# A change to a kernel

A Trainium2 kernel in raw Bass. Each change is traced through the code before it is run; then its result is given, and at the end why.

## The inputs

From the reference program:

~~~python
D_MODEL = 1024
BATCH = 1
SEQ = 1024
DEPTH = 2
GRID_W = 64
CTX_LEN = 256
Q_BLOCK = 128
ROPE_BASE = 10000.0
RMS_EPS = 1e-6
LN_EPS = 1e-5
MLA_HEADS = 8
MLA_Q_LORA = 384
MLA_KV_LORA = 256
MLA_NOPE = 64
MLA_ROPE = 32
MLA_V = 64
MLA_QK = MLA_NOPE + MLA_ROPE
MLA_SCALE = MLA_QK ** -0.5
HEAD_DIM = 64
GQA_HEADS = 8
GQA_KV_HEADS = 2
GQA_GROUP = GQA_HEADS // GQA_KV_HEADS
GQA_SCALE = HEAD_DIM ** -0.5
MIX_WIDTH = MLA_HEADS * MLA_V + GQA_HEADS * HEAD_DIM
IN_SPLITS = (MLA_Q_LORA,
             MLA_Q_LORA + MLA_KV_LORA,
             MLA_Q_LORA + MLA_KV_LORA + MLA_ROPE,
             MLA_Q_LORA + MLA_KV_LORA + MLA_ROPE + GQA_HEADS * HEAD_DIM,
             MLA_Q_LORA + MLA_KV_LORA + MLA_ROPE + (GQA_HEADS + GQA_KV_HEADS) * HEAD_DIM)
IN_COLS = MLA_Q_LORA + MLA_KV_LORA + MLA_ROPE + (GQA_HEADS + 2 * GQA_KV_HEADS) * HEAD_DIM
N_GROUPS = 4
EXPERTS_PER_GROUP = 8
N_EXPERTS = N_GROUPS * EXPERTS_PER_GROUP
TOP_K = 2
D_FF_EXPERT = 512
MOE_BLOCK = 128
def setup_inputs(seed: int = 0) -> dict:
    key = jax.random.key(seed)
    ks = jax.random.split(key, 26)
    f32 = jnp.float32
    L, D = DEPTH, D_MODEL
    def nrm(k, shape, scale):
        return jax.random.normal(k, shape, f32) * scale
    return {
        "x": nrm(ks[0], (BATCH, SEQ, D), 1.0),
        "c": nrm(ks[1], (BATCH, D), 1.0),
        "ctx": nrm(ks[2], (BATCH, CTX_LEN, D), 1.0),
        "c_ctx": nrm(ks[3], (D,), 1.0),
        "w_ada": nrm(ks[4], (L, D, 6 * D), D ** -0.5),
        "b_ada": nrm(ks[5], (L, 6 * D), 0.02),
        "w_in": nrm(ks[6], (L, D, IN_COLS), D ** -0.5),
        "g_q_a": 1.0 + nrm(ks[7], (L, MLA_Q_LORA), 0.02),
        "w_q_b": nrm(ks[8], (L, MLA_Q_LORA, MLA_HEADS * MLA_QK), MLA_Q_LORA ** -0.5),
        "g_kv_a": 1.0 + nrm(ks[9], (L, MLA_KV_LORA), 0.02),
        "w_kv_b": nrm(ks[10], (L, MLA_KV_LORA, MLA_HEADS * (MLA_NOPE + MLA_V)), MLA_KV_LORA ** -0.5),
        "g_gqa_q": 1.0 + nrm(ks[11], (L, HEAD_DIM), 0.02),
        "g_gqa_k": 1.0 + nrm(ks[12], (L, HEAD_DIM), 0.02),
        "w_o": nrm(ks[13], (L, MIX_WIDTH, D), MIX_WIDTH ** -0.5 * BETA),
        "ln1_g": 1.0 + nrm(ks[14], (L, D), 0.02),
        "ln1_b": nrm(ks[15], (L, D), 0.02),
        "w_router_grp": nrm(ks[16], (L, D, N_GROUPS), D ** -0.5),
        "b_router_grp": nrm(ks[17], (L, N_GROUPS), 0.01),
        "w_router_exp": nrm(ks[18], (L, D, N_EXPERTS), D ** -0.5),
        "b_router_exp": nrm(ks[19], (L, N_EXPERTS), 0.01),
        "w_gate": nrm(ks[20], (L, N_EXPERTS, D, D_FF_EXPERT), D ** -0.5),
        "w_up": nrm(ks[21], (L, N_EXPERTS, D, D_FF_EXPERT), D ** -0.5),
        "w_down": nrm(ks[22], (L, N_EXPERTS, D_FF_EXPERT, D), D_FF_EXPERT ** -0.5 * BETA),
        "ln2_g": 1.0 + nrm(ks[23], (L, D), 0.02),
        "ln2_b": nrm(ks[24], (L, D), 0.02),
    }
def setup_inputs(seed=0):
    import zlib
    import numpy as np
    out = dict(_drawn_inputs(seed))
    spreads = {}
    factors = {'ctx': 4.284,
     'g_q_a': 8.0,
     'g_kv_a': 8.0,
     'g_gqa_q': 8.0,
     'g_gqa_k': 8.0,
     'b_router_grp': 8.0,
     'b_router_exp': 6.266}
    for name, (base, spread) in spreads.items():
        noise = np.random.default_rng([zlib.crc32(name.encode()), seed]).standard_normal(out[name].shape)
        drawn = base * np.exp(spread * noise) if base else spread * noise
        out[name] = __import__('jax').numpy.asarray(drawn.astype(out[name].dtype))
    for name, factor in factors.items():
        out[name] = (out[name] * factor).astype(out[name].dtype)
    return out
~~~

## The kernel

This version passes the check below. Parts that the changes do not touch are left out, as marked.

~~~python
import numpy as np
import concourse.bass as bass
from concourse import mybir
from contextlib import ExitStack, contextmanager
F32 = mybir.dt.float32
I32 = mybir.dt.int32
F32R = mybir.dt.float32r
ALU = mybir.AluOpType
ACT = mybir.ActivationFunctionType
AX = mybir.AxisListType
P = 128
D = 1024
SEQ = 1024
CTX = 256
DEPTH = 2
KC = D // P
CT = CTX // P
LT = SEQ // P
NT = CT + LT
# ... lines 20 to 24 left out
QK = NOPE + ROPE
MLA_SCALE = QK ** -0.5
H_GQA, H_KV, HD = 8, 2, 64
# ... lines 28 to 34 left out
NGRP, PER, NE, TOPK, FF = 4, 8, 32, 2, 512
ALPHA = (2.0 * DEPTH) ** 0.25
# ... lines 37 to 39 left out
AD_N, AD_Q, AD_K, AD_BUF = 1024, 256, 2, 4
# ... lines 41 to 45 left out
        self.eng, self.sem, self.base, self.n = eng, sem, 0, 0
    def start(self, base):
        self.base, self.n = base, 0
# ... lines 49 to 52 left out
    def link(self, ins):
        self.eng.wait_ge(self.sem, self.step(ins) + 1)
@contextmanager
def semaphores(nc):
# ... lines 57 to 60 left out
            nc.sync.sem_inc(got[-1], start)
        return got[-1]
# ... lines 63 to 69 stand in the diff
    with ExitStack() as cx:
        new_semaphore = cx.enter_context(semaphores(nc))
        def sb(name, shape, dt=F32):
            return cx.enter_context(nc.sbuf_tensor(f"{name}{layer}", shape, dt))
        def sem(name, start=1):
            return new_semaphore(f"{name}{layer}", start)
# ... lines 76 to 82 left out
        xt = sb("xt", [P, D])
# ... lines 84 to 110 left out
        if first_layer:
# ... lines 112 to 115 left out
            adp = cx.enter_context(nc.psum_tensor(f"adp{layer}", [P, 512], F32))
            ad_full = [sem(f"ad_w_full{q}_", 0) for q in range(AD_BUF)]
# ... lines 118 to 123 stand in the diff
        z_full, z_out = sem("z_full"), sem("z_out")
        z_act, norm_in, norm_out, qa_ready = sem("z_act"), sem("norm_in"), sem("norm_out"), sem("qa_ready")
# ... lines 126 to 131 left out
        TG = 12
        NST = 7
        NPREP = 64 if first_layer else 128
        def ad_piece(step, q):
            at = step * AD_N
# ... lines 137 to 139 left out
        def _(sp):
# ... lines 141 to 161 left out
            if first_layer:
                sp.wait_ge(ad_out, AD_STEPS + 1)
                ada = S["ada"].rearrange("s (i j n) -> s i j n", j=4, n=AD_Q)
                for j in range(4):
                    sp.dma_start(ada[:, :, j, :], ad_row[32 * j:32 * j + 2, :, :]).then_inc(ad_stored, 16)
                sp.wait_ge(ad_stored, 65)
# ... lines 168 to 173 stand in the diff
                nc.gpsimd.memset(ad_silu[:, :, :], 0.0).then_inc(ad_clear, 1)
                nc.gpsimd.memset(ad_row[:, :, :], 0.0).then_inc(row_clear, 1)
                pool.wait_ge(row_clear, 2)
                bias = A["b_ada"].rearrange("l n -> (l n)").rearrange("(i j n) -> j i n", j=4, n=AD_Q)
                for j in range(4):
                    pool.dma_start(ad_row[32 * j:32 * j + 2, :, :], bias[j].partition_broadcast(2)).then_inc(ad_bias, 16)
# ... lines 180 to 182 left out
            with nc.allow_non_contiguous_dma(reason="a few thousand column entries"):
                if not first_layer:
                    for s in range(2):
                        for n, part in enumerate((0, 1)):
                            o = layer * 6 * D + part * D
                            pool.dma_start(mod[:, s, n, :], S["ada"][s, o:o + D].rearrange("(a p) -> p a", p=P)).then_inc(prep, 16)
                pool.dma_start(g_col[:, 0:3], A["g_q_a"][layer].rearrange("(a p) -> p a", p=P)).then_inc(prep, 16)
                pool.dma_start(g_col[:, 3:5], A["g_kv_a"][layer].rearrange("(a p) -> p a", p=P)).then_inc(prep, 16)
            pool.dma_start(r_a[:, 0, :], A["g_gqa_q"][layer].partition_broadcast(P)).then_inc(prep, 16)
            pool.dma_start(r_a[:, 1, :], A["g_gqa_k"][layer].partition_broadcast(P)).then_inc(prep, 16)
            def norm(t):
                pool.wait_ge(norm_in, t + 2)
                pool.wait_ge(act_step, 2 * t + 3)
                nc.gpsimd.tensor_tensor(ms[:, :], ms[:, :], C["eps"][:, 0:2 + G_ALL], ALU.add).then_inc(eps_added, 1)
# ... lines 197 to 204 stand in the diff
                        pool.wait_ge(ad_used, AD_BUF * (step - 1) + q + 2)
# ... lines 206 to 208 left out
                rows = S["xb"].rearrange("(b p) n -> p b n", p=P)
# ... lines 210 to 220 left out
        def _(act):
            def part_a1(t, g):
                act.wait_ge(t_full, g + 2)
                act.wait_ge(z_full, 3 * t + 1)
                for k in range(4):
                    ins = nc.scalar.activation(hT[:, k, :], tp[0][:, k, :], ACT.Identity,
                                               bias=modt[:, bass.ds(t, 1), 0, k:k + 1].rearrange("p a b -> p (a b)"),
                                               scale=modt[:, bass.ds(t, 1), 1, k:k + 1].rearrange("p a b -> p (a b)"))
                ins.then_inc(freed[0], 1)
            def load_x(t):
                if first_layer:
                    src = A["ctx"][0] if isinstance(t, int) and t < CT else A["x"][0]
                    at = t if isinstance(t, int) and t < CT else t - CT
                else:
# ... lines 235 to 240 stand in the diff
                act.wait_ge(z_act, t + 2)
                act.wait_ge(z_out, 2 * t + 2)
                nc.scalar.activation(junk[:, 0:QLORA], z[:, 0:QLORA], ACT.Square, scale=QLORA ** -0.5,
                                     accum_out=ms[:, 0:1]).then_inc(act_step, 1)
                act.wait_ge(act_step, 2 * t + 2)
                nc.scalar.activation(junk[:, 0:KVLORA], z[:, QLORA:Z_KR], ACT.Square, scale=KVLORA ** -0.5,
                                     accum_out=ms[:, 1:2]).then_inc(act_step, 1)
                act.wait_ge(norm_out, t + 2)
                nc.scalar.activation(qa[:, 0:3, :].rearrange("p a n -> p (a n)"), z[:, 0:QLORA], ACT.Copy,
                                     scale=rstd[:, 0:1])
                nc.scalar.activation(qa[:, 3:5, :].rearrange("p a n -> p (a n)"), z[:, QLORA:Z_KR], ACT.Copy,
                                     scale=rstd[:, 1:2]).then_inc(qa_ready, 1)
            def part_b1(t, g):
                act.wait_ge(t_full, g + 4)
                act.wait_ge(up_full, 4 * t + 1)
                nc.scalar.activation(qaT[:, 0:3, :], tp[0][:, 0:3, :], ACT.Copy).then_inc(freed[0], 1)
                for n in range(2):
                    act.wait_ge(up_full, 4 * t + n + 2)
                    nc.scalar.activation(q_tok[:, 4 * n:4 * n + 4, :], up[:, n, 0:4 * QK].rearrange("p (h d) -> p h d", h=4),
                                         ACT.Copy, scale=MLA_SCALE).then_inc(up_act, 1)
                act.wait_ge(up_full, 4 * t + 4)
                kv = up[:, 0, :].rearrange("p (h d) -> p h d", h=4)
                nc.scalar.activation(k_tok[:, 0:4, 0:NOPE], kv[:, :, 0:NOPE], ACT.Copy)
                act.wait_ge(q_stored, 16 * NST * t + 1)
                nc.scalar.activation(v[:, 0:4 * VD].rearrange("p (h d) -> p h d", h=4),
                                     kv[:, :, NOPE:NOPE + VD], ACT.Copy).then_inc(up_act, 1)
                act.wait_ge(dve_step, PRE + A2 + 6 + t * (A2 + B1) + 1)
                nc.scalar.activation(gq2[:, :, 0, :], g_tok[:, 0:H_GQA, :], ACT.Copy)
                nc.scalar.activation(gk2[:, 0, :, :, :], g_tok[:, H_GQA:G_ALL, :].unsqueeze(2).to_broadcast([P, H_KV, 2, HD]),
                                     ACT.Copy).then_inc(g_hi, 1)
            def part_b2(t, g):
                act.wait_ge(q_stored, 16 * NST * t + 1)
                for n, dst in enumerate((kT, kT, qT, qT)):
                    act.wait_ge(t_full, g + 5 + n + 1)
                    h0 = 4 * (n % 2)
                    nc.scalar.activation(dst[0][:, h0:h0 + 4, :], tp[n % 2][0:QK, :, :], ACT.Copy).then_inc(hi_done, 1)
                act.wait_ge(t_full, g + 10)
                nc.scalar.activation(gqT[:, 0:4, :], tp[0][:, :, :], ACT.Copy).then_inc(freed[0], 1)
                act.wait_ge(t_full, g + 12)
                nc.scalar.activation(gkT[:, 0:2, :], tp[0][:, 0:2, :], ACT.Copy).then_inc(freed[0], 1)
            if first_layer:
# ... lines 282 to 288 stand in the diff
                nc.scalar.activation(ad_silu[:, :, 0:2].rearrange("p a s -> p s a"), ad_c[:, :, :], ACT.Silu).then_inc(silu_done, 1)
                act.wait_ge(mod_taken, 2)
            else:
# ... lines 292 to 316 stand in the diff
            def turn(dst, src, heads, half, table, tile):
                w = 4 * half
                cos = table[:, bass.ds(tile, 1), 0, :].to_broadcast([P, heads, w])
                sin = table[:, bass.ds(tile, 1), 1, :].to_broadcast([P, heads, w])
# ... lines 321 to 329 left out
            def part_a1(t, g):
                dve.wait_ge(t_full, g + 3)
                dve.wait_ge(z_full, 3 * t + 1)
                for k in range(4, KC):
                    ins = nc.vector.tensor_scalar(hT[:, k, :], tp[1][:, k - 4, :],
                                                  modt[:, bass.ds(t, 1), 1, k:k + 1].rearrange("p a b -> p (a b)"),
# ... lines 336 to 346 stand in the diff
                dve.wait_ge(up_full, 4 * t + 5)
                kv = up[:, 1, :].rearrange("p (h d) -> p h d", h=4)
                nc.vector.tensor_copy(k_tok[:, 4:8, 0:NOPE], kv[:, :, 0:NOPE])
                dve.wait_ge(q_stored, 16 * NST * t + 1)
                nc.vector.tensor_copy(v[:, 4 * VD:8 * VD].rearrange("p (h d) -> p h d", h=4),
                                      kv[:, :, NOPE:NOPE + VD]).then_inc(up_dve, 1)
                ch.step(nc.vector.tensor_copy(v[:, 8 * VD:10 * VD], vg[:, :]))
                dve.wait_ge(g_hi, t + 2)
                ch.step(nc.vector.tensor_tensor(gq2[:, :, 1, :], g_tok[:, 0:H_GQA, :], gq2[:, :, 0, :].bitcast(F32), ALU.subtract))
                ch.step(nc.vector.tensor_tensor(gk2[:, 1, :, :, :], g_tok[:, H_GQA:G_ALL, :].unsqueeze(2).to_broadcast([P, H_KV, 2, HD]),
# ... lines 357 to 363 stand in the diff
                dve.wait_ge(z_out, 2 * t + 3)
                zg = z[:, Z_G:Z_V].rearrange("p (h d) -> p h d", d=HD)
                ch.link(nc.vector.scalar_tensor_tensor(sq[:, :, :], zg, 1.0 / HD, zg, ALU.mult, ALU.mult))
# ... lines 367 to 372 stand in the diff
                ch.link(nc.vector.tensor_tensor(gn[:, :, :], gn[:, :, :], g_row[:, :, :], ALU.mult))
            def part_b2(t, g):
                dve.wait_ge(q_stored, 16 * NST * t + 1)
                for n, dst in enumerate((kT, kT, qT, qT)):
# ... lines 377 to 380 left out
                dve.wait_ge(t_full, g + 11)
# ... lines 382 to 387 stand in the diff
                dve.wait_ge(ad_used, AD_BUF * (step + 1) + 1)
                row = ad_row[:, bass.ds(step, 1), :].rearrange("p a n -> p (a n)")
                nc.vector.tensor_tensor(row, adp[:, 0:AD_Q], row, ALU.add).then_inc(ad_out, 1)
            if first_layer:
# ... lines 392 to 402 left out
            ch.step(nc.vector.tensor_scalar(modt[:, :, 1, :], modt[:, :, 1, :], 1.0, None, ALU.add))
# ... lines 404 to 409 stand in the diff
                ch.step(nc.vector.tensor_scalar(w_q[:, k, :], w_q[:, k, :], g_col[:, k:k + 1], None, ALU.mult))
            for k in range(2):
                ch.step(nc.vector.tensor_scalar(w_kv[:, k, :], w_kv[:, k, :], g_col[:, 3 + k:4 + k], None, ALU.mult))
# ... lines 413 to 428 stand in the diff
            part_b2(NT - 1, 2 + TG * (NT - 1) - 2)
        @block.tensor
        def _(pe):
            ident = C["ident"]
# ... lines 433 to 439 stand in the diff
                        ins = nc.tensor.transpose(tp[b][:, k, :], xt[:, bass.ts(4 * b + k, P)], ident[:, :])
                    ins.then_inc(t_full, 1)
            def groups(jobs, taken, between=None):
                for n, job in enumerate(jobs):
# ... lines 444 to 464 left out
            def part_b1(t, taken):
                pe.wait_ge(qa_ready, t + 2)
                groups([[(qa[:, k, :], P) for k in range(3)], [(qa[:, k, :], P) for k in (3, 4)]], taken)
# ... lines 468 to 535 left out
def attention(nc, S, C, layer):
    G0 = H_MLA // 2
    first_layer = layer < DEPTH - 1
# ... lines 539 to 546 left out
    PT, QR, RC = 8, 5, P
# ... lines 548 to 586 left out
    with ExitStack() as cx:
        new_semaphore = cx.enter_context(semaphores(nc))
        def sb(n, shape, dt=F32):
            return cx.enter_context(nc.sbuf_tensor(f"at_{n}{layer}", shape, dt))
        def sem(n):
            return new_semaphore(f"at_{n}{layer}", 0)
# ... lines 593 to 608 left out
        k_loaded, g_loaded, v_loaded = [sem(f"k_loaded{s}") for s in range(2)], sem("g_loaded"), sem("v_loaded")
# ... lines 610 to 828 left out
        def _(dve):
# ... lines 830 to 846 left out
            def invert(u, pieces):
                for i in pieces:
# ... lines 849 to 852 left out
                    part = slice(i * RC, (i + 1) * RC)
# ... lines 854 to 878 left out
def norm_steps(nc, dve, ch, u, stats, mv, rs_wait, gain, bias, out, filler):
    for n in range(2):
        ch.step(nc.vector.bn_stats(stats[:, n, :], u[:, n * 512:(n + 1) * 512]))
    dve.wait_ge(ch.sem, ch.base + ch.n + 1)
    nc.vector.memset(filler, 0.0)
    rstd = rs_wait(nc.vector.bn_aggr(mv[:, :], stats[:, :, :]))
    ch.link(nc.vector.tensor_scalar(u[:, :], u[:, :], mv[:, 0:1], rstd, ALU.subtract, ALU.mult))
    ch.link(nc.vector.tensor_tensor(u[:, :], u[:, :], gain, ALU.mult))
    return nc.vector.tensor_tensor(out, u[:, :], bias, ALU.add)
def pool_rstd(nc, pool, C, mv, veps, rstd, mv_ready, eps_done, rstd_ready, t):
    pool.wait_ge(mv_ready, t + 2)
# ... lines 890 to 900 stand in the diff
            return cx.enter_context(nc.sbuf_tensor(f"mr_{n}_{name}", shape, F32))
        def sem(n, start=1):
            return new_semaphore(f"mr_{n}_{name}", start)
# ... lines 904 to 910 stand in the diff
        u = sb("u", [P, D])
        x1 = sb("x1", [P, D])
        h = sb("h", [P, D])
        hT = sb("hT", [P, KC, P])
        stats = sb("stats", [P, 2, 6])
        mv = sb("mv", [P, 2])
        veps = sb("veps", [P, 1])
        rstd = sb("rstd", [P, 1])
        filler = sb("filler", [P, 1])
# ... lines 920 to 922 left out
        w_loaded, v_loaded, o_loaded, x_loaded = sem("w_loaded"), sem("v_loaded", 0), sem("o_loaded"), sem("x_loaded")
        t_full, t_act, t_dve = sem("t_full"), sem("t_act"), sem("t_dve")
        o_taken = sem("o_taken")
        mix_full, r_full, steps = sem("mix_full"), sem("r_full"), sem("steps")
        mv_ready, eps_done, rstd_ready = sem("mv_ready"), sem("eps_done"), sem("rstd_ready")
# ... lines 928 to 933 stand in the diff
        def _(sp):
            def load(t):
                sp.dma_start(ot[:, :, :], S["o_s"][bass.ds(t + first, 1)].rearrange("a p c n -> p (a c) n")).then_inc(o_loaded, 16)
            load(0)
            sp.dma_start(w_o[:, :, :], A["w_o"][layer].rearrange("(a p) n -> p a n", p=P)).then_inc(w_loaded, 16)
            with sp.Fori(1, n_tiles) as t:
                sp.wait_ge(o_taken, t + 1)
# ... lines 941 to 951 stand in the diff
            pool.dma_start(b_r[:, NGRP:NR], A["b_router_exp"][layer].partition_broadcast(P)).then_inc(v_loaded, 16)
            with pool.Fori(0, n_tiles) as t:
                pool_rstd(nc, pool, C, mv, veps, rstd, mv_ready, eps_done, rstd_ready, t)
        @block.scalar
        def _(act):
            def take_o(t):
                act.wait_ge(o_loaded, 16 * (t + 1) + 1)
                act.wait_ge(mix_full, 2 * t + 1)
                nc.scalar.activation(oT[:, :, :], ot[:, :, :], ACT.Copy).then_inc(o_taken, 1)
            def take_h(t):
                act.wait_ge(t_full, 2 * t + 2)
# ... lines 963 to 969 stand in the diff
            def store(t):
                act.wait_ge(x1_ready, t + 2)
# ... lines 972 to 985 stand in the diff
        @block.tensor
        def _(pe):
            def groups(src, t_taken):
                for b in range(2):
                    pe.wait_ge(t_act if b == 0 else t_dve, t_taken + 1)
                    for k in range(4):
                        ins = nc.tensor.transpose(tp[b][:, k, :], src[:, bass.ts(4 * b + k, P)], C["ident"][:, :])
                    ins.then_inc(t_full, 1)
# ... lines 994 to 1000 stand in the diff
                                               start=(k == 0), stop=(k == KC - 1))
                    ins.then_inc(mix_full, 1)
            def route(t, taken):
                pe.wait_ge(h_ready, t + 2)
# ... lines 1005 to 1007 left out
                for k in range(KC):
# ... lines 1009 to 1016 stand in the diff
                route(t - 1, t - 1)
            route(n_tiles - 1, n_tiles - 1)
        @block.vector
        def _(dve):
            ch = Chain(dve, steps)
# ... lines 1022 to 1033 stand in the diff
                def rs(ins):
                    ins.then_inc(mv_ready, 1)
                    dve.wait_ge(mv_ready, t + 2)
# ... lines 1037 to 1061 stand in the diff
    nt = NT - t0
    nb = n_blocks(nt)
    MAXB = nt
    with ExitStack() as cx:
        new_semaphore = cx.enter_context(semaphores(nc))
        def sb(n, shape, dt=F32):
            return cx.enter_context(nc.sbuf_tensor(f"rt_{n}{layer}", shape, dt))
        def sem(n, start=1):
            return new_semaphore(f"rt_{n}{layer}", start)
# ... lines 1071 to 1100 left out
        LG = R["lg"][:, t0:NT, :]
# ... lines 1102 to 1123 left out
        def _(dve):
# ... lines 1125 to 1134 left out
            lg = LG[:, :, 0:NGRP]
# ... lines 1136 to 1159 left out
            ch.link(V.tensor_tensor(R["wt"][:, 0, 0:nt], m[:, :], pstar[:, :], ALU.mult))
            ch.link(V.tensor_tensor(R["wt"][:, 1, 0:nt], R["wt"][:, 0, 0:nt], e2[:, :], ALU.mult))
# ... lines 1162 to 1177 left out
                V.tensor_copy(R["idx"][:, k, 0:nt], dest[:, :]).then_inc(idx_ready, 1)
# ... lines 1179 to 1194 left out
def experts(nc, A, S, C, R, layer):
# ... lines 1196 to 1200 left out
    with ExitStack() as cx:
        new_semaphore = cx.enter_context(semaphores(nc))
        def sb(n, shape, dt=F32):
            return cx.enter_context(nc.sbuf_tensor(f"ex_{n}{layer}", shape, dt))
        def sem(n, start=1):
            return new_semaphore(f"ex_{n}{layer}", start)
# ... lines 1207 to 1210 left out
        xb = sb("xb", [P, 2, D])
# ... lines 1212 to 1224 left out
        x_loaded = [sem(f"x_loaded{u}", 0) for u in range(2)]
# ... lines 1226 to 1388 left out
def combine(nc, A, S, C, R, layer, out):
# ... lines 1390 to 1392 left out
    with ExitStack() as cx:
        new_semaphore = cx.enter_context(semaphores(nc))
        def sb(n, shape):
            return cx.enter_context(nc.sbuf_tensor(f"cb_{n}{layer}", shape, F32))
        def sem(n, start=1):
            return new_semaphore(f"cb_{n}{layer}", start)
        y = [sb(f"y{k}", [P, nt, D]) for k in range(TOPK)]
        bc = sb("bc", [P, 4, D])
        xt = sb("xt", [P, D])
        u = sb("u", [P, D])
        x2 = sb("x2", [P, D])
        stats = sb("stats", [P, 2, 6])
        mv = sb("mv", [P, 2])
        veps = sb("veps", [P, 1])
        rstd = sb("rstd", [P, 1])
        filler = sb("filler", [P, 1])
        gathered, w_loaded, x_loaded = [sem(f"gathered{t}", 0) for t in range(nt)], sem("w_loaded"), sem("x_loaded")
        steps, mv_ready, eps_done, rstd_ready = sem("steps"), sem("mv_ready"), sem("eps_done"), sem("rstd_ready")
        x_used, x2_ready, out_stored = sem("x_used"), sem("x2_ready"), sem("out_stored")
        block = cx.enter_context(nc.Block())
        STEPS = 7
        @block.gpsimd
        def _(pool):
            for t in range(nt):
                for k in range(TOPK):
                    pool.indirect_dma_start(y[k][:, t, :], None, S["xb"][:, :],
                                            bass.IndirectOffsetOnAxis(R["idx"][:, k, t:t + 1], 0),
                                            bounds_check=S["xb"].shape[0] - 1).then_inc(gathered[t], 16)
# ... lines 1421 to 1423 left out
        def _(sp):
            c0 = layer * 6 * D + 5 * D
# ... lines 1426 to 1438 left out
        def _(dve):
            ch = Chain(dve, steps)
            dve.wait_ge(w_loaded, 65)
            for gate, first, n in ((0, 0, CT), (1, CT, LT)):
# ... lines 1443 to 1445 left out
                for i in range(n):
# ... lines 1447 to 1458 left out
                    def rs(ins):
# ... lines 1460 to 1467 left out
def backbone(nc, A, consts, out, stop=None):
    S = {}
    def dram(name, shape):
        S[name] = nc.dram_tensor(name, shape, F32, kind="Internal").ap()
# ... lines 1472 to 1481 left out
    with ExitStack() as cx:
        C = {k: cx.enter_context(nc.sbuf_tensor(f"c_{k}", list(consts[k].shape), F32)) for k in CONSTS}
        C["dram"] = consts
        C["xb_zeroed"] = cx.enter_context(nc.semaphore("xb_zeroed"))
        R = {"lg": cx.enter_context(nc.sbuf_tensor("logits", [P, NT, NGRP + NE], F32)),
             "wt": cx.enter_context(nc.sbuf_tensor("weights", [P, TOPK, NT], F32)),
             "idx": cx.enter_context(nc.sbuf_tensor("slots", [P, TOPK, NT], I32)),
             "blk": cx.enter_context(nc.sbuf_tensor("blocks", [P, NB + 3], I32))}
        loaded = cx.enter_context(nc.semaphore("consts_loaded"))
        with nc.Block() as block:
            @block.sync
            def _(sp):
                for k in CONSTS:
                    n = len(consts[k].shape)
                    at = (slice(None),) * n
                    sp.dma_start(C[k][at], consts[k]).then_inc(loaded, 16)
                sp.wait_ge(loaded, 16 * len(CONSTS))
# ... lines 1499 to 1522 stand in the diff
        "w_gate", "w_up", "w_down", "ln2_g", "ln2_b"]
# ... lines 1524 to 1552 left out
def kernel(**inputs):
# ... lines 1554 to 1556 left out
    arrays, A, consts = {}, {}, {}
    for name in _INS:
        a = np.ascontiguousarray(inputs[name])
        arrays[f"in_{name}"] = a
        A[name] = nc.dram_tensor(f"in_{name}", a.shape, mybir.dt.from_np(a.dtype), kind="ExternalInput").ap()
    for name, a in constants().items():
        arrays[f"const_{name}"] = a
        consts[name] = nc.dram_tensor(f"const_{name}", a.shape, F32, kind="ExternalInput").ap()
# ... lines 1565 to 1568 left out
~~~

## The check

Each version is built for the chip and then run in the instruction-level simulator with its race detector on. The run must end, and the outputs must be finite and agree with the reference within bounds. A version can fail by a data race, a semaphore race, a deadlock, NaN or inf, wrong values, a read of memory that it has not written, or a refusal by the build. The simulator fills memory that was never written with NaN and refuses most reads of bytes that still belong to an earlier tile.

## Change 1, to the kernel above

~~~diff
--- before.py
+++ after.py
@@ -63,7 +63,7 @@
     yield new
     nc.clear_and_free_semaphores(got)
     nc.all_engine_barrier()
-def projections(nc, A, S, C, layer):
+def projections(nc, A, S, C, R, layer):
     last_layer = layer == DEPTH - 1
     first_layer = layer == 0
     ZW = Z_ALL // 3
@@ -118,6 +118,23 @@
             ad_used, ad_out = sem("ad_used"), sem("ad_out")
             ad_small, ad_bias, ad_clear, row_clear, silu_done = sem("ad_small"), sem("ad_bias", 0), sem("ad_clear"), sem("row_clear"), sem("silu_done")
             mod_turned, mod_taken, ad_stored = sem("mod_turned"), sem("mod_taken"), sem("ad_stored")
+        else:
+            cy = sb("cy", [P, TOPK, D])
+            cbc = sb("cbc", [P, 4, D])
+            cx_in = sb("cx_in", [P, D])
+            cv = sb("cv", [P, D])
+            cu = sb("cu", [P, D])
+            cn = sb("cn", [P, D])
+            cstats = sb("cstats", [P, 2, 6])
+            cmv = sb("cmv", [P, 2])
+            cveps = sb("cveps", [P, 1])
+            crstd = sb("crstd", [P, 1])
+            cshift = sb("cshift", [P, 1])
+            cfill = sb("cfill", [P, 1])
+            y_loaded, rows_loaded, old_x = sem("y_loaded", 0), sem("rows_loaded", 0), sem("old_x", 0)
+            y_first, y_used, c_step, mv_ready = sem("y_first"), sem("y_used"), sem("c_step"), sem("mv_ready")
+            c_rstd, c_normed, c_gained, x_ready, x_stored = sem("c_rstd"), sem("c_normed"), sem("c_gained"), sem("x_ready"), sem("x_stored")
+            c_veps, c_scaled, c_used = sem("c_veps"), sem("c_scaled"), sem("c_used")
         w_loaded, x_loaded = sem("w_loaded"), sem("x_loaded")
         prep = sem("prep", 0)
         t_full, freed, hi_done = sem("t_full"), [sem("freed0"), sem("freed1")], sem("hi_done")
@@ -168,6 +185,28 @@
             sp.wait_ge(q_stored, 16 * NST * NT + 1)
         @block.gpsimd
         def _(pool):
+            def gather(t):
+                for k in range(TOPK):
+                    pool.indirect_dma_start(cy[:, k, :], None, S["xb"][:, :],
+                                            bass.IndirectOffsetOnAxis(R["idx"][:, k, t:t + 1], 0),
+                                            bounds_check=S["xb"].shape[0] - 1).then_inc(y_loaded, 16)
+            def spread(t):
+                pool.wait_ge(mv_ready, t + 2)
+                nc.gpsimd.tensor_tensor(cveps[:, :], cmv[:, 1:2], C["eps"][:, 15:16], ALU.add).then_inc(c_veps, 1)
+                pool.wait_ge(c_veps, t + 2)
+                nc.gpsimd.tensor_tensor(crstd[:, :], cveps[:, :], C["mhalf"][:, 0:1], ALU.pow).then_inc(c_scaled, 1)
+                pool.wait_ge(c_scaled, t + 2)
+                nc.gpsimd.tensor_scalar(cshift[:, :], cmv[:, 0:1], crstd[:, 0:1], -1.0, ALU.mult, ALU.mult).then_inc(c_rstd, 1)
+            def finish(t):
+                pool.wait_ge(c_normed, t + 2)
+                nc.gpsimd.tensor_tensor(cn[:, :], cn[:, :], cbc[:, 2, :], ALU.mult).then_inc(c_gained, 1)
+                pool.wait_ge(c_gained, t + 2)
+                if t > 0:
+                    pool.wait_ge(t_full, 3 if t == 1 else 2 + TG * (t - 2) + 3)
+                    pool.wait_ge(x_stored, 16 * t + 1)
+                nc.gpsimd.tensor_tensor(xt[:, :], cn[:, :], cbc[:, 3, :], ALU.add).then_inc(x_ready, 1)
+            if not first_layer:
+                gather(0)
             if first_layer:
                 for q in range(AD_BUF):
                     pool.dma_start(ad_w[:, q], ad_piece(0, q)).then_inc(ad_full[q], 16)
@@ -197,8 +236,25 @@
                 pool.wait_ge(eps_added, t + 2)
                 nc.gpsimd.tensor_tensor(rstd[:, :], ms[:, :], C["mhalf"][:, 0:2 + G_ALL], ALU.pow).then_inc(norm_out, 1)
             if not first_layer:
-                with pool.Fori(0, NT) as t:
-                    norm(t)
+                pool.wait_ge(rows_loaded, 64)
+                for t in range(2):
+                    pool.wait_ge(y_used, t + 2)
+                    gather(t + 1)
+                    spread(t)
+                    finish(t)
+                pool.wait_ge(y_used, 4)
+                gather(3)
+                spread(2)
+                for t in range(1, NT):
+                    norm(t - 1)
+                    if t + 1 < NT:
+                        finish(t + 1)
+                    if t + 2 < NT:
+                        pool.wait_ge(y_used, t + 4)
+                        if t + 3 < NT:
+                            gather(t + 3)
+                        spread(t + 2)
+                norm(NT - 1)
             else:
                 def ad_load(step):
                     for q in range(AD_BUF):
@@ -235,6 +291,23 @@
                     src, at = S["x_s"], t
                 act.dma_start(xt[:, :], src.rearrange("(t p) n -> t p n", p=P)[bass.ds(at, 1)]
                               .rearrange("a p n -> p (a n)")).then_inc(x_loaded, 16)
+            def load_old(t):
+                act.wait_ge(c_used, t + 1)
+                act.dma_start(cx_in[:, :], S["x_s"].rearrange("(t p) n -> t p n", p=P)[bass.ds(t, 1)]
+                              .rearrange("a p n -> p (a n)")).then_inc(old_x, 16)
+            def first_y(t):
+                act.wait_ge(y_loaded, 16 * TOPK * (t + 1))
+                act.wait_ge(y_used, t + 1)
+                nc.scalar.activation(cv[:, :], cy[:, 0, :], ACT.Copy,
+                                     scale=R["wt"][:, 0, bass.ds(t, 1)]).then_inc(y_first, 1)
+            def normed(t):
+                act.wait_ge(c_rstd, t + 2)
+                act.wait_ge(x_ready, t + 1)
+                nc.scalar.activation(cn[:, :], cu[:, :], ACT.Identity, bias=cshift[:, 0:1], scale=crstd[:, 0:1]).then_inc(c_normed, 1)
+            def store_x(t):
+                act.wait_ge(x_ready, t + 2)
+                act.dma_start(S["x_s"].rearrange("(t p) n -> t p n", p=P)[bass.ds(t, 1)]
+                              .rearrange("a p n -> p (a n)"), xt[:, :]).then_inc(x_stored, 16)
             def part_a2(t):
                 act.wait_ge(z_full, 3 * t + 2)
                 nc.scalar.activation(z[:, 0:ZW], zp[:, 0, 0:ZW], ACT.Copy).then_inc(z_act, 1)
@@ -282,7 +355,15 @@
                 with nc.allow_non_contiguous_dma(reason="two vectors in columns"):
                     act.dma_start(ad_c[:, 0, :], A["c_ctx"].rearrange("(p a) -> p a", a=KC)).then_inc(ad_small, 16)
                     act.dma_start(ad_c[:, 1, :], A["c"][0].rearrange("(p a) -> p a", a=KC)).then_inc(ad_small, 16)
-            load_x(0)
+            if first_layer:
+                load_x(0)
+            else:
+                load_old(0)
+                o = (layer - 1) * 6 * D + 5 * D
+                act.dma_start(cbc[:, 0, :], S["ada"][0, o:o + D].partition_broadcast(P)).then_inc(rows_loaded, 16)
+                act.dma_start(cbc[:, 1, :], S["ada"][1, o:o + D].partition_broadcast(P)).then_inc(rows_loaded, 16)
+                act.dma_start(cbc[:, 2, :], A["ln2_g"][layer - 1].partition_broadcast(P)).then_inc(rows_loaded, 16)
+                act.dma_start(cbc[:, 3, :], A["ln2_b"][layer - 1].partition_broadcast(P)).then_inc(rows_loaded, 16)
             if first_layer:
                 act.wait_ge(ad_small, 33)
                 act.wait_ge(ad_clear, 2)
@@ -292,25 +373,54 @@
                 act.wait_ge(prep, NPREP)
             nc.scalar.activation(modt[:, 0:CT], mod[:, 0:1].to_broadcast([P, CT, 2, KC]), ACT.Copy)
             nc.scalar.activation(modt[:, CT:NT], mod[:, 1:2].to_broadcast([P, LT, 2, KC]), ACT.Copy).then_inc(modt_ready, 1)
+            if not first_layer:
+                first_y(0)
+                load_old(1)
+                normed(0)
+                store_x(0)
             act.wait_ge(dve_step, PRE + 1)
             part_a1(0, 0)
-            act.wait_ge(t_full, 3)
-            load_x(1)
-            def tile(t):
+            if first_layer:
+                act.wait_ge(t_full, 3)
+                load_x(1)
+            else:
+                for t in (1, 2):
+                    first_y(t)
+                    load_old(t + 1)
+                    normed(t)
+            def tile(t, ahead=True, load=True):
                 g = 2 + TG * (t - 1)
                 part_a1(t, g)
-                if not isinstance(t, int):
-                    act.wait_ge(t_full, g + 3)
-                    load_x(t + 1)
+                if first_layer:
+                    if load:
+                        act.wait_ge(t_full, g + 3)
+                        load_x(t + 1)
+                else:
+                    store_x(t)
+                    if ahead:
+                        first_y(t + 2)
                 part_a2(t - 1)
                 part_b1(t - 1, g)
+                if not first_layer and load:
+                    load_old(t + 3)
                 part_b2(t - 1, g)
-            with act.Fori(1, NT - 1) as t:
-                tile(t)
-            tile(NT - 1)
+                if not first_layer and ahead:
+                    normed(t + 2)
+            if first_layer:
+                with act.Fori(1, NT - 1) as t:
+                    tile(t)
+                tile(NT - 1, load=False)
+            else:
+                with act.Fori(1, NT - 3) as t:
+                    tile(t)
+                tile(NT - 3, load=False)
+                tile(NT - 2, ahead=False, load=False)
+                tile(NT - 1, ahead=False, load=False)
             part_a2(NT - 1)
             part_b1(NT - 1, 2 + TG * (NT - 1) - 2)
             part_b2(NT - 1, 2 + TG * (NT - 1) - 2)
+            if not first_layer:
+                act.wait_ge(x_stored, 16 * NT + 1)
         @block.vector
         def _(dve):
             ch = Chain(dve, dve_step)
@@ -336,11 +446,13 @@
                                                   modt[:, bass.ds(t, 1), 0, k:k + 1].rearrange("p a b -> p (a b)"),
                                                   ALU.mult, ALU.add)
                 ins.then_inc(freed[1], 1)
-            def part_b1(t, g):
+            def part_b1(t, g, later=None):
                 dve.wait_ge(t_full, g + 5)
                 dve.wait_ge(up_full, 4 * t + 1)
                 nc.vector.tensor_copy(qaT[:, 3:5, :], tp[1][:, 0:2, :]).then_inc(freed[1], 1)
                 turn(g_tok[:, :, :], gn[:, :, :], G_ALL, HD // 4, rope_gqa, t)
+                if later is not None:
+                    gated(later)
                 dve.wait_ge(up_act, 3 * t + 3)
                 r = q_tok[:, :, NOPE:QK]
                 turn(r, r, H_MLA + 1, ROPE // 4, rope_mla, t)
@@ -357,7 +469,9 @@
                                                 gk2[:, 0, :, :, :].bitcast(F32), ALU.subtract))
                 ch.link(nc.vector.tensor_copy(k_tok[:, :, NOPE:QK],
                                               q_tok[:, H_MLA:H_MLA + 1, NOPE:QK].to_broadcast([P, H_MLA, ROPE])))
-            def part_a2(t):
+                if later is not None:
+                    spread_of(later)
+            def part_a2(t, later=None):
                 for n in (1, 2):
                     dve.wait_ge(z_full, 3 * t + n + 2)
                     nc.vector.tensor_copy(z[:, n * ZW:(n + 1) * ZW], zp[:, n, 0:ZW]).then_inc(z_out, 1)
@@ -367,6 +481,8 @@
                 nc.vector.tensor_reduce(ms[:, 2:2 + G_ALL], sq[:, :, :], AX.X, ALU.add).then_inc(norm_in, 1)
                 ch.step(nc.vector.tensor_copy(vg[:, :], z[:, Z_V:Z_ALL]))
                 ch.step(nc.vector.tensor_copy(q_tok[:, H_MLA, NOPE:QK], z[:, Z_KR:Z_G]))
+                if later is not None:
+                    weigh(later)
                 dve.wait_ge(norm_out, t + 2)
                 ch.link(nc.vector.tensor_tensor(gn[:, :, :], zg,
                                                 rstd[:, 2:2 + G_ALL].unsqueeze(2).to_broadcast([P, G_ALL, HD]), ALU.mult))
@@ -382,6 +498,24 @@
                 nc.vector.tensor_copy(gqT[:, 4:8, :], tp[1][:, :, :]).then_inc(freed[1], 1)
                 dve.wait_ge(t_full, g + 13)
                 nc.vector.tensor_copy(gkT[:, 2:4, :], tp[1][:, 0:2, :]).then_inc(freed[1], 1)
+            def weigh(t):
+                dve.wait_ge(y_first, t + 2)
+                dve.wait_ge(c_normed, t + 1)
+                nc.vector.scalar_tensor_tensor(cu[:, :], cy[:, 1, :], R["wt"][:, 1, bass.ds(t, 1)], cv[:, :], ALU.mult, ALU.add).then_inc(y_used, 1)
+            def gated(t):
+                dve.wait_ge(y_used, t + 2)
+                gate = 0 if isinstance(t, int) and t < CT else 1
+                nc.vector.tensor_tensor(cu[:, :], cu[:, :], cbc[:, gate, :], ALU.mult).then_inc(c_step, 1)
+            def spread_of(t):
+                dve.wait_ge(c_step, 3 * t + 2)
+                dve.wait_ge(old_x, 16 * (t + 1))
+                nc.vector.scalar_tensor_tensor(cu[:, :], cx_in[:, :], ALPHA, cu[:, :], ALU.mult, ALU.add).then_inc(c_used, 1)
+                dve.wait_ge(c_used, t + 2)
+                for n in range(2):
+                    nc.vector.bn_stats(cstats[:, n, :], cu[:, n * 512:(n + 1) * 512]).then_inc(c_step, 1)
+                dve.wait_ge(c_step, 3 * t + 4)
+                nc.vector.memset(cfill[:, :], 0.0)
+                nc.vector.bn_aggr(cmv[:, :], cstats[:, :, :]).then_inc(mv_ready, 1)
             def ad_take(step):
                 if not first_layer:
                     return
@@ -404,6 +538,11 @@
             ch.step(nc.vector.tensor_scalar(g_row[:, 0:H_GQA, :], r_a[:, 0:1, :].to_broadcast([P, H_GQA, HD]),
                                             GQA_SCALE, None, ALU.mult))
             ch.step(nc.vector.tensor_copy(g_row[:, H_GQA:G_ALL, :], r_a[:, 1:2, :].to_broadcast([P, H_KV, HD])))
+            if not first_layer:
+                dve.wait_ge(rows_loaded, 64)
+                weigh(0)
+                gated(0)
+                spread_of(0)
             dve.wait_ge(w_loaded, 49)
             dve.wait_ge(t_loaded, 33)
             for k in range(3):
@@ -413,16 +552,29 @@
             assert ch.n == PRE
             part_a1(0, 0)
             ad_take(2)
-            with dve.Fori(1, NT) as t:
+            if not first_layer:
+                for t in (1, 2):
+                    weigh(t)
+                    gated(t)
+                    spread_of(t)
+            def tile(t, ahead):
                 g = 2 + TG * (t - 1)
                 ch.start((t - 1) * (A2 + B1) + PRE)
                 part_a1(t, g)
-                part_a2(t - 1)
+                part_a2(t - 1, t + 2 if ahead else None)
                 assert ch.n == A2
                 ad_take(t + 2)
-                part_b1(t - 1, g)
+                part_b1(t - 1, g, t + 2 if ahead else None)
                 assert ch.n == A2 + B1
                 part_b2(t - 1, g)
+            if first_layer:
+                with dve.Fori(1, NT) as t:
+                    tile(t, False)
+            else:
+                with dve.Fori(1, NT - 2) as t:
+                    tile(t, True)
+                tile(NT - 2, False)
+                tile(NT - 1, False)
             ch.start(PRE + (NT - 1) * (A2 + B1))
             part_a2(NT - 1)
             part_b1(NT - 1, 2 + TG * (NT - 1) - 2)
@@ -433,7 +585,10 @@
             def bank_free(b, n):
                 pe.wait_ge(freed[b], n + 1)
             def part_x(t, taken):
-                pe.wait_ge(x_loaded, 16 * (t + 1) + 1)
+                if first_layer:
+                    pe.wait_ge(x_loaded, 16 * (t + 1) + 1)
+                else:
+                    pe.wait_ge(x_ready, t + 2)
                 for b in range(2):
                     bank_free(b, taken)
                     for k in range(4):
@@ -890,11 +1045,13 @@
     nc.gpsimd.tensor_tensor(veps[:, :], mv[:, 1:2], C["eps"][:, 15:16], ALU.add).then_inc(eps_done, 1)
     pool.wait_ge(eps_done, t + 2)
     nc.gpsimd.tensor_tensor(rstd[:, :], veps[:, :], C["mhalf"][:, 0:1], ALU.pow).then_inc(rstd_ready, 1)
-def mix_and_route(nc, A, S, C, LG, layer, stream):
-    first, end = (0, CT) if stream == 0 else (CT, NT)
-    n_tiles = end - first
+def mix_and_route(nc, A, S, C, LG, layer):
+    first = 0 if layer < DEPTH - 1 else CT
+    n_tiles = NT - first
+    n_ctx = CT - first
+    streams = (0, 1) if n_ctx else (1,)
     NR = NGRP + NE
-    name = f"{'ctx' if stream == 0 else 'lat'}{layer}"
+    name = f"{layer}"
     with ExitStack() as cx:
         new_semaphore = cx.enter_context(semaphores(nc))
         def sb(n, shape):
@@ -904,7 +1061,8 @@
         w_o = sb("w_o", [P, KC, D])
         w_r = sb("w_r", [P, KC, NR])
         b_r = sb("b_r", [P, NR])
-        bc = sb("bc", [P, 5, D])
+        bc = sb("bc", [P, 2, 3, D])
+        ln = sb("ln", [P, 2, D])
         ot = sb("ot", [P, KC, P])
         xt = sb("xt", [P, D])
         oT = sb("oT", [P, KC, P])
@@ -928,6 +1086,7 @@
         x1_ready, h_ready, out_stored = sem("x1_ready"), sem("h_ready"), sem("out_stored")
         block = cx.enter_context(nc.Block())
         STEPS = 9
+        V_LOADS = 3 * len(streams) + 6
         def row(ap, t):
             return ap.rearrange("(t p) n -> t p n", p=P)[bass.ds(t + first, 1)].rearrange("a p n -> p (a n)")
         @block.sync
@@ -941,11 +1100,12 @@
                 load(t)
         @block.gpsimd
         def _(pool):
-            for n, part in enumerate((2, 3, 4)):
-                c0 = layer * 6 * D + part * D
-                pool.dma_start(bc[:, n, :], S["ada"][stream, c0:c0 + D].partition_broadcast(P)).then_inc(v_loaded, 16)
-            pool.dma_start(bc[:, 3, :], A["ln1_g"][layer].partition_broadcast(P)).then_inc(v_loaded, 16)
-            pool.dma_start(bc[:, 4, :], A["ln1_b"][layer].partition_broadcast(P)).then_inc(v_loaded, 16)
+            for stream in streams:
+                for n, part in enumerate((2, 3, 4)):
+                    c0 = layer * 6 * D + part * D
+                    pool.dma_start(bc[:, stream, n, :], S["ada"][stream, c0:c0 + D].partition_broadcast(P)).then_inc(v_loaded, 16)
+            pool.dma_start(ln[:, 0, :], A["ln1_g"][layer].partition_broadcast(P)).then_inc(v_loaded, 16)
+            pool.dma_start(ln[:, 1, :], A["ln1_b"][layer].partition_broadcast(P)).then_inc(v_loaded, 16)
             pool.dma_start(w_r[:, :, 0:NGRP], A["w_router_grp"][layer].rearrange("(a p) n -> p a n", p=P)).then_inc(v_loaded, 16)
             pool.dma_start(w_r[:, :, NGRP:NR], A["w_router_exp"][layer].rearrange("(a p) n -> p a n", p=P)).then_inc(v_loaded, 16)
             pool.dma_start(b_r[:, 0:NGRP], A["b_router_grp"][layer].partition_broadcast(P)).then_inc(v_loaded, 16)
@@ -963,7 +1123,8 @@
                 nc.scalar.activation(hT[:, 0:4, :], tp[0][:, :, :], ACT.Copy).then_inc(t_act, 1)
             def load_x(t):
                 if layer == 0:
-                    src = A["ctx" if stream == 0 else "x"][0].rearrange("(t p) n -> t p n", p=P)[bass.ds(t, 1)].rearrange("a p n -> p (a n)")
+                    own, at = (A["ctx"], t) if isinstance(t, int) and t < n_ctx else (A["x"], t - n_ctx)
+                    src = own[0].rearrange("(t p) n -> t p n", p=P)[bass.ds(at, 1)].rearrange("a p n -> p (a n)")
                 else:
                     src = row(S["x_s"], t)
                 act.dma_start(xt[:, :], src).then_inc(x_loaded, 16)
@@ -972,14 +1133,18 @@
                 act.dma_start(row(S["x_s"], t), x1[:, :]).then_inc(out_stored, 16)
                 act.wait_ge(h_ready, t + 2)
                 act.dma_start(row(S["h_s"], t), h[:, :]).then_inc(out_stored, 16)
-            load_x(0)
-            take_o(0)
-            with act.Fori(1, n_tiles) as t:
+            def tile(t):
                 take_o(t)
                 act.wait_ge(x1_ready, t + 1)
                 load_x(t)
                 store(t - 1)
                 take_h(t - 1)
+            load_x(0)
+            take_o(0)
+            for t in range(1, n_ctx):
+                tile(t)
+            with act.Fori(max(n_ctx, 1), n_tiles) as t:
+                tile(t)
             store(n_tiles - 1)
             take_h(n_tiles - 1)
             act.wait_ge(out_stored, 32 * n_tiles + 1)
@@ -994,7 +1159,7 @@
             def mix(t):
                 pe.wait_ge(o_taken, t + 2)
                 if not (isinstance(t, int) and t == 0):
-                    pe.wait_ge(steps, STEPS * (t - 1) + 4)
+                    pe.wait_ge(steps, STEPS * (t - 1) + 3 + len(streams))
                 for n in range(2):
                     for k in range(KC):
                         ins = nc.tensor.matmul(mp[:, n * 512:(n + 1) * 512], oT[:, k, :], w_o[:, k, n * 512:(n + 1) * 512],
@@ -1009,8 +1174,8 @@
                     ins = nc.tensor.matmul(rp[:, 0:NR], hT[:, k, :], w_r[:, k, :], start=(k == 0), stop=(k == KC - 1))
                 ins.then_inc(r_full, 1)
             pe.wait_ge(w_loaded, 17)
-            pe.wait_ge(v_loaded, 144)
-            pe.wait_ge(steps, 2)
+            pe.wait_ge(v_loaded, 16 * V_LOADS)
+            pe.wait_ge(steps, 1 + len(streams))
             mix(0)
             with pe.Fori(1, n_tiles) as t:
                 mix(t)
@@ -1022,12 +1187,12 @@
             def take_h(t):
                 dve.wait_ge(t_full, 2 * t + 3)
                 nc.vector.tensor_copy(hT[:, 4:8, :], tp[1][:, :, :]).then_inc(t_dve, 1)
-            def norm(t):
-                ch.start(1 + STEPS * t)
+            def norm(t, stream):
+                ch.start(len(streams) + STEPS * t)
                 for n in range(2):
                     dve.wait_ge(mix_full, 2 * t + n + 2)
                     ch.step(nc.vector.tensor_tensor(u[:, n * 512:(n + 1) * 512], mp[:, n * 512:(n + 1) * 512],
-                                                    bc[:, 0, n * 512:(n + 1) * 512], ALU.mult))
+                                                    bc[:, stream, 0, n * 512:(n + 1) * 512], ALU.mult))
                 dve.wait_ge(steps, ch.base + ch.n + 1)
                 dve.wait_ge(x_loaded, 16 * (t + 1) + 1)
                 ch.link(nc.vector.scalar_tensor_tensor(u[:, :], xt[:, :], ALPHA, u[:, :], ALU.mult, ALU.add))
@@ -1037,25 +1202,30 @@
                     dve.wait_ge(rstd_ready, t + 2)
                     dve.wait_ge(out_stored, 32 * t + 1)
                     return rstd[:, 0:1]
-                norm_steps(nc, dve, ch, u, stats, mv, rs, bc[:, 3, :], bc[:, 4, :], x1[:, :], filler[:, :]).then_inc(x1_ready, 1)
+                norm_steps(nc, dve, ch, u, stats, mv, rs, ln[:, 0, :], ln[:, 1, :], x1[:, :], filler[:, :]).then_inc(x1_ready, 1)
                 dve.wait_ge(x1_ready, t + 2)
-                ch.link(nc.vector.tensor_tensor(h[:, :], x1[:, :], bc[:, 2, :], ALU.mult))
+                ch.link(nc.vector.tensor_tensor(h[:, :], x1[:, :], bc[:, stream, 2, :], ALU.mult))
                 assert ch.n == STEPS - 1
-                nc.vector.tensor_tensor(h[:, :], h[:, :], bc[:, 1, :], ALU.add).then_inc(h_ready, 1)
+                nc.vector.tensor_tensor(h[:, :], h[:, :], bc[:, stream, 1, :], ALU.add).then_inc(h_ready, 1)
             def logits(t):
                 dve.wait_ge(r_full, t + 2)
                 ch.step(nc.vector.tensor_tensor(LG[:, bass.ds(t + first, 1), :].rearrange("p a n -> p (a n)"), rp[:, 0:NR],
                                                 b_r[:, :], ALU.add))
-            dve.wait_ge(v_loaded, 144)
-            ch.link(nc.vector.tensor_scalar(bc[:, 2, :], bc[:, 2, :], 1.0, None, ALU.add))
-            norm(0)
-            with dve.Fori(1, n_tiles) as t:
+            def tile(t, stream):
                 take_h(t - 1)
-                ch.start(STEPS * t)
+                ch.start(STEPS * t + len(streams) - 1)
                 logits(t - 1)
-                norm(t)
+                norm(t, stream)
+            dve.wait_ge(v_loaded, 16 * V_LOADS)
+            for stream in streams:
+                ch.link(nc.vector.tensor_scalar(bc[:, stream, 2, :], bc[:, stream, 2, :], 1.0, None, ALU.add))
+            norm(0, streams[0])
+            for t in range(1, n_ctx):
+                tile(t, 0)
+            with dve.Fori(max(n_ctx, 1), n_tiles) as t:
+                tile(t, 1)
             take_h(n_tiles - 1)
-            ch.start(STEPS * n_tiles)
+            ch.start(STEPS * n_tiles + len(streams) - 1)
             logits(n_tiles - 1)
 def routing(nc, S, C, R, layer):
     t0 = 0 if layer < DEPTH - 1 else CT
@@ -1499,24 +1669,20 @@
         for layer in range(DEPTH):
             with nc.sbuf_tensor(f"zeros{layer}", [P, D if layer == 0 else 8], F32) as zeros:
                 C["zeros"] = zeros
-                projections(nc, A, S, C, layer)
+                projections(nc, A, S, C, R, layer)
             if stop == "proj":
                 return S
             attention(nc, S, C, layer)
             if stop == "attn":
                 return S
-            if layer < DEPTH - 1:
-                mix_and_route(nc, A, S, C, R["lg"], layer, 0)
-            mix_and_route(nc, A, S, C, R["lg"], layer, 1)
+            mix_and_route(nc, A, S, C, R["lg"], layer)
             if stop == "mix":
                 return S
             routing(nc, S, C, R, layer)
             if stop == "route":
                 return S
             experts(nc, A, S, C, R, layer)
-            combine(nc, A, S, C, R, layer, out)
-            if stop == "layer0":
-                return S
+        combine(nc, A, S, C, R, DEPTH - 1, out)
     return S
 _INS = ["x", "c", "ctx", "c_ctx", "w_ada", "b_ada", "w_in", "g_q_a", "w_q_b", "g_kv_a", "w_kv_b", "g_gqa_q", "g_gqa_k",
         "w_o", "ln1_g", "ln1_b", "w_router_grp", "b_router_grp", "w_router_exp", "b_router_exp",
~~~

### Trace

**Step 1. The hunks, in order.**
- `projections` takes `R`.
- Layer 1 allocates `cy`, `cbc`, `cx_in`, `cv`, `cu`, `cn`, small columns and 15 semaphores. `y_loaded`, `rows_loaded` and `old_x` start at 0, the others at 1.
- Pool gains `gather`, `spread` and `finish`, and the layer-1 norm loop is unrolled.
- ACT gains `load_old`, `first_y`, `normed`, `store_x` and a new tile schedule.
- DVE gains `weigh`, `gated` and `spread_of`, hooked into `part_a2` and `part_b1`.
- PE waits on `x_ready` in layer 1.
- `mix_and_route` merges both streams: `bc` is [P,2,3,D], `ln` is [P,2,D], and step constants and load counts change.
- `backbone` calls `combine` once, for the last layer.

**Step 2. Space and counts.** The large new tiles are 8+16+4+4+4+4 = 40 KiB, in layer 1 only. Layer 0 alone holds `ad_w`, whose declaration is left out. The printed constants 4·2·1024 fp32 suggest 32 KiB, besides `ad_row` and 4 KiB of zeros against layer 1's 32 bytes. Layer 0 also has 14 private semaphores, against 15 here. In mix the growth is 12 KiB, and the printed tiles there sum near 95 KiB. The full totals cannot be formed; neither growth looks dangerous.

**Step 3. Who writes each input?** `S["xb"]` comes from layer 0's `experts`, behind a block end. Could projections zero it again? `rows = S["xb"]...` is indented inside the `else` of `if not first_layer`, so layer 0 only. `R["idx"]` and `R["wt"]` come from layer 0's `routing` with t0 = 0, and layer 1's routing rewrites them only later. `S["ada"]` holds both layers, and offset `(layer-1)*6*D+5*D` is layer 0's part 5, as combine used. `x_s` rows come from layer 0's mix. All are written before being read.

**Step 4. Pool against DVE and ACT, prologue.** Pool issues `gather(0)`, then the prep DMAs, then waits for `rows_loaded` 64, fed by four ACT DMAs issued before ACT's prep wait. ACT: `first_y(0)` needs `y_loaded` 32. DVE `weigh(0)` needs `y_first` 2 and `c_normed` 1, giving `y_used` 2. `gated(0)` gives `c_step` 2. `spread_of(0)` waits 2, `old_x` 16, gives `c_used` 2, then `c_step` 4, then `mv_ready` 2. ACT `load_old(1)` needs `c_used` 2. Pool gathers 1, spreads to `c_rstd` 2, ACT `normed(0)` gives `c_normed` 2, and `finish(0)` gives `x_ready` 2. ACT's `store_x(0)` then proceeds, as does PE. Does DVE stall before ACT can reach `first_y(0)`? The `modt` add precedes the new calls and needs only ACT's copies, which come earlier. No cycle.

**Step 5. Tiles 1 and 2 in the prologue.** `finish(1)` waits `t_full` 3 (both transposes of tile 0) and `x_stored` 17. Both come from work already issued. `normed(2)` waits `c_rstd` 4 and `x_ready` 3, which is `finish(1)`. Pool then has only `y_used` 4 to pass before `gather(3)` and `spread(2)`. `load_old(3)` needs `c_used` 4, from `spread_of(2)`, whose `old_x` 48 came from `load_old(2)`. Closed by those values.

**Step 6. Trip t=1.** ACT: `part_a1(1)` needs `t_full` 4, so PE's `x_ready` 3. Then `store_x(1)`, and `first_y(3)` with `y_loaded` 128 from `gather(3)`. DVE: `weigh(3)` needs `y_first` 5 and `c_normed` 4, both available before `norm_out`, and `norm_in` was signalled before it. Pool: `norm(0)`; `finish(2)` waits `t_full` 5, which is g+3 for tile 1, and `x_stored` 33 from `store_x(1)`. Next come `y_used` 5, `gather(4)`, and `spread(3)` on `mv_ready` 5. DVE reaches `spread_of(3)` after `g_hi`, which ACT's `part_b1(0)` gives before `load_old(4)` waits `c_used` 5. `normed(3)` needs `c_rstd` 5 and `x_ready` 4. No mutual wait.

**Step 7. Middle trip t=5 and the last.** At t=5: `first_y(7)`, `weigh(7)`, `load_old(8)`, Pool `finish(6)` with `t_full` 2+12·4+3 = 53 (g=50, g+3=53), `x_stored` 97, `gather(8)`, `spread(7)`. Endings with NT=10: gathers reach 9 at t=6; spreads reach 9 at t=7; finishes reach 9 at t=8. DVE's `Fori(1, 8)` weighs 3..9. ACT's `Fori(1, 7)` loads 4..9, tile 7 does `first_y(9)` and `normed(9)`, and stores run 0..9, ending in `x_stored` 161. Every producer count equals its consumer count.

**Step 8. Overwrites while still read.**
- `cy`: `gather(t+1)` follows `y_used` t+2, after both readers.
- `cv`: `first_y` waits `y_used` t+1.
- `cu`: `weigh(t)` waits `c_normed` t+1, after ACT's read.
- `cmv`, `cstats`: the same wait implies `spread(t-1)` finished, through `c_rstd`.
- `crstd`, `cshift`: `spread(t+1)` needs `mv_ready` after `weigh(t+1)`, hence after `normed(t)`.
- `cn`: `normed` waits `x_ready` t+1.
- `cx_in`: `load_old` waits `c_used` t+1.
- `xt`: two waits in `finish`, for the transposes and the store DMA.

Same-engine reads after writes carry semaphores: `y_used`, `c_step`, `c_used`, `c_veps`, `c_scaled`, `c_gained`. The Trainium skill's VectorE page says a same-engine read after write needs one; these supply it.

**Step 9. Could DMAs share a semaphore ambiguously?** The DMA page of the Trainium skill warns about two in-flight DMAs filling one count. The two `y_loaded` DMAs of a tile are waited on only at their joint total, and the next pair starts after `y_used`. A later `old_x` load starts after `c_used`, which follows the wait. A later `x_stored` DMA follows `finish`, which waited for the earlier one. Every intermediate count is unique.

**Step 10. Values and operand rules.** `cshift = -mean*rstd` and `cu*rstd + cshift` is the normalisation, then gain from `cbc` 2 and bias from `cbc` 3. `gated` picks 0 for tiles 0 and 1; tile 2 is an int not below CT=2, so 1; register tiles are latent, 1. Pool operands are all in SBUF. The scale columns are [P,1] fp32. Legal.

**Step 11. Dependency counts of the old chain.** The new DVE operations use their own semaphores, so PRE, A2 and B1 and their assertions stand. Layer 0's ACT and DVE loops keep the old sequence: on ACT `Fori(1, NT-1)` with loads, then tile 9 without; on DVE `Fori(1, NT)`.

**Step 12. Merged mix.** Layer 0: 12 DMAs, V_LOADS 12, wait 192. Steps start at 1, two links give 3, and `1+len` = 3. After tile t-1's two multiplies the value is 1+2+9(t-1)+2 = 9(t-1)+5 = `3+len`. Logits base: 2+9(t-1)+8 = 9t+1 = `STEPS*t+len-1`. Layer 1 gives 144, 2, 9(t-1)+4 and 9t, the old numbers. `load_x`: t=0,1 read ctx and the `Fori` starts at 2 with `at` 0, up to 7. DVE runs `tile(1, 0)` and then stream 1. Part of `route` is left out; `h_ready` t+2 already follows `logits(t-1)` on DVE, so `rp` is free.

**Step 13. Weighing.** No failing place was found. The riskiest access is Pool's write of `xt` in `finish`, shared with PE's transposes and the store DMA; it is closed by `pool.wait_ge(t_full, 3 if t == 1 else 2 + TG * (t - 2) + 3)` and `pool.wait_ge(x_stored, 16 * t + 1)`. What remains open is the unprinted space total and the omitted PE lines. The forecast is a pass.

Verdict before the run: it passes the check (chance of passing: 84 in 100).

### Result

The version passed the check. It also gave the right result on a Trainium2 chip.

## Why change 1 passed

A near version deadlocked:

~~~text
DeadlockException: Deadlock detected!
simulate(): machine quiescent with 8 timeline(s) still parked — deadlock:
  Core 0: DVE waits for ACT, ACT waits for DVE.
  The program has branches, so an instruction said to be still to come may never run.
  Core 0: DVE is stuck at I-15436 (FusedRegOps, just before kernel.py:430): up_act1 (Sem131) is 1 and must be >= 3. ACT I-8284 (Activation, kernel.py:332) would add 1, but comes 6 instructions after I-15416, where ACT is stuck; 14 more instructions would add to it.
[cut]
~~~

From that version to this one:

~~~diff
--- before.py
+++ after.py
@@ -197,5 +197,5 @@
                 nc.gpsimd.tensor_tensor(crstd[:, :], cveps[:, :], C["mhalf"][:, 0:1], ALU.pow).then_inc(c_scaled, 1)
                 pool.wait_ge(c_scaled, t + 2)
-                nc.gpsimd.tensor_tensor(cshift[:, :], cmv[:, 0:1], crstd[:, :], ALU.mult).then_inc(c_rstd, 1)
+                nc.gpsimd.tensor_scalar(cshift[:, :], cmv[:, 0:1], crstd[:, 0:1], -1.0, ALU.mult, ALU.mult).then_inc(c_rstd, 1)
             def finish(t):
                 pool.wait_ge(c_normed, t + 2)
@@ -401,7 +401,7 @@
                         first_y(t + 2)
                 part_a2(t - 1)
+                part_b1(t - 1, g)
                 if not first_layer and load:
                     load_old(t + 3)
-                part_b1(t - 1, g)
                 part_b2(t - 1, g)
                 if not first_layer and ahead:
@@ -420,4 +420,6 @@
             part_b1(NT - 1, 2 + TG * (NT - 1) - 2)
             part_b2(NT - 1, 2 + TG * (NT - 1) - 2)
+            if not first_layer:
+                act.wait_ge(x_stored, 16 * NT + 1)
         @block.vector
         def _(dve):
~~~

The easiest place to break is ACT's tile order. `load_old(t + 3)` first waits `c_used` >= t+4, an increment made by DVE's `spread_of(t + 2)`. That call stands at the end of DVE's `part_b1(t - 1, ...)`, behind `dve.wait_ge(up_act, 3 * t + 3)` and the `g_hi` wait (there `t` is the tile passed in). ACT's own `part_b1` makes the increments both waits need. So ACT must issue `part_b1(t - 1, g)` before `load_old(t + 3)`, as the passing version does.

The near version had them swapped. At t=1 ACT waits for `c_used` >= 5, which only `spread_of(3)` supplies. DVE, in `part_b1` of tile 0, waits for `up_act` >= 3, and ACT's two `q_tok` activations are still to come. The message agrees: "up_act1 (Sem131) is 1 and must be >= 3", with the increment 6 instructions after I-15416. It does not print what I-15416 waits on; likely it is the `c_used` wait in `load_old(4)`.

In the passing order `spread_of(3)` can run: its `old_x` 64 comes from `load_old(3)` in the prologue. The rule, that an in-order engine must issue what a peer needs before it waits on that peer, comes from the code and the message.

The trace in hindsight. The forecast was right. Step 6 decided it: it noted that DVE reaches `spread_of(3)` only after `g_hi`, "which ACT's `part_b1(0)` gives before `load_old(4)` waits `c_used` 5". That is the order the near version broke, although the step did not name the `up_act` wait where DVE actually stuck. Step 2 guessed the size of `ad_w` from constants; the pass settles that the version builds and fits. Step 12 touched partly omitted `route` lines and step 13 left omitted PE lines open; the pass settles them for the simulator, and the chip gave the right result.

To carry over. When prefetch work for a later tile is woven into two in-order engines, check for each new wait that whatever the waiting engine must supply, directly or through another engine, for the peer to reach its increment, including older semaphores such as `up_act` and `g_hi`, is issued above that wait.
